# SSD chunk loop: decay rows double-buffered through the idle square buffer and prefetched earlier, with the D-skip scaling moved to the scalar engine

A Trainium2 kernel in raw Bass, reviewed for correctness before it was run.

## The reference

~~~python
import math
import jax, jax.numpy as jnp
from jax import lax
import numpy as np
D_MODEL = 1024
BATCH = 1
SEQ = 512
DEPTH = 2
DEC_BATCH = 1
DEC_SEQ = 32
PAST_LEN = 256
CHUNK = 64
PLE_DIM = 256
EPS = 1e-6
GM_CHUNK = 128
GM_GROUPS = 8
GM_DIM = D_MODEL
GM_GDIM = GM_DIM // GM_GROUPS
SSM_HEADS = 16
SSM_HEAD_DIM = 64
SSM_DIM = SSM_HEADS * SSM_HEAD_DIM
SSM_GROUPS = 2
SSM_STATE = 128
SSM_CONV = 4
SSM_CONV_DIM = SSM_DIM + 2 * SSM_GROUPS * SSM_STATE
RET_HEADS = 8
RET_DK = 128
RET_DV = 256
RET_QK = RET_HEADS * RET_DK
RET_V = RET_HEADS * RET_DV
ROPE_BASE = 10000.0
D_FF = 2816
FFN_CONV = 3
IN0 = 2 * GM_DIM + SSM_DIM + SSM_CONV_DIM + SSM_HEADS
MIX0 = GM_DIM + SSM_DIM
IN1 = 2 * RET_QK + 2 * RET_V
SPLIT0 = (GM_DIM, 2 * GM_DIM, 2 * GM_DIM + SSM_DIM, 2 * GM_DIM + SSM_DIM + SSM_CONV_DIM)
SPLIT1 = (RET_QK, 2 * RET_QK, 2 * RET_QK + RET_V)
kernel_name = 'chunk_causal_gmlp_ssd_retention_convffn_step'
def rmsnorm(x, g):
    xf = x.astype(jnp.float32)
    y = xf * lax.rsqrt(jnp.mean(xf * xf, axis=-1, keepdims=True) + EPS)
    return (y * g.astype(jnp.float32)).astype(x.dtype)
def causal_dwconv(x, buf, w, b):
    width = w.shape[0]
    length = x.shape[1]
    xp = jnp.concatenate([buf.astype(x.dtype), x], axis=1)
    y = b.astype(x.dtype)
    for k in range(width):
        y = y + w[k] * xp[:, k:k + length]
    return y, xp[:, length:]
def gmlp_mix(u, v, v_gain, w_s, b_s):
    bsz, length, _ = u.shape
    n = min(length, GM_CHUNK)
    u = jax.nn.gelu(u)
    v = rmsnorm(jax.nn.gelu(v).reshape(bsz, length, GM_GROUPS, GM_GDIM), v_gain.reshape(GM_GROUPS, GM_GDIM))
    pos = jnp.arange(n)
    mask = (pos[None, :] // CHUNK) <= (pos[:, None] // CHUNK)
    w = jnp.where(mask[None], w_s[:, :n, :n], 0.0).astype(v.dtype)
    vc = v.reshape(bsz, length // n, n, GM_GROUPS, GM_GDIM)
    s = jnp.einsum('gij,bcjgd->bcigd', w, vc) + b_s[:, :n].T[None, None, :, :, None].astype(v.dtype)
    return u * s.reshape(bsz, length, GM_DIM), v.reshape(bsz, length, GM_DIM)
def ssd_scan(x, dt, a, bm, cm, h0):
    f32 = jnp.float32
    bsz, length = x.shape[:2]
    t_len = min(length, CHUNK)
    nc = length // t_len
    r = SSM_HEADS // SSM_GROUPS
    xs = (x * dt[..., None]).astype(f32).reshape(bsz, nc, t_len, SSM_GROUPS, r, SSM_HEAD_DIM)
    da = (dt.astype(f32) * a.astype(f32)).reshape(bsz, nc, t_len, SSM_GROUPS, r)
    bc = bm.astype(f32).reshape(bsz, nc, t_len, SSM_GROUPS, SSM_STATE)
    cc = cm.astype(f32).reshape(bsz, nc, t_len, SSM_GROUPS, SSM_STATE)
    cs = jnp.cumsum(da, axis=2)
    tril = jnp.tril(jnp.ones((t_len, t_len), bool))[None, None, :, :, None, None]
    seg = cs[:, :, :, None] - cs[:, :, None, :]
    lmat = jnp.exp(jnp.where(tril, seg, -jnp.inf))
    cb = jnp.einsum('bctgn,bcsgn->bctsg', cc, bc)
    y_diag = jnp.einsum('bctsg,bctsgr,bcsgrp->bctgrp', cb, lmat, xs)
    decay_to_end = jnp.exp(cs[:, :, -1:] - cs)
    chunk_states = jnp.einsum('bctgn,bctgr,bctgrp->bcgrpn', bc, decay_to_end, xs)
    chunk_decay = jnp.exp(cs[:, :, -1])
    def step(h, inp):
        st, dec = inp
        return h * dec[..., None, None] + st, h
    h_init = h0.astype(f32).reshape(bsz, SSM_GROUPS, r, SSM_HEAD_DIM, SSM_STATE)
    h_last, h_prev = lax.scan(step, h_init, (jnp.moveaxis(chunk_states, 1, 0), jnp.moveaxis(chunk_decay, 1, 0)))
    h_prev = jnp.moveaxis(h_prev, 0, 1)
    y_off = jnp.einsum('bctgn,bcgrpn,bctgr->bctgrp', cc, h_prev, jnp.exp(cs))
    y = (y_diag + y_off).reshape(bsz, length, SSM_HEADS, SSM_HEAD_DIM)
    return y, h_last.reshape(bsz, SSM_HEADS, SSM_HEAD_DIM, SSM_STATE).astype(h0.dtype)
def mamba_mix(z, xbc, dt_raw, conv_buf, h0, conv_w, conv_b, dt_bias, a_log, d_skip, norm_g):
    bsz, length = z.shape[:2]
    xbc, new_buf = causal_dwconv(xbc, conv_buf, conv_w, conv_b)
    xbc = jax.nn.silu(xbc)
    xh, bm, cm = jnp.split(xbc, [SSM_DIM, SSM_DIM + SSM_GROUPS * SSM_STATE], axis=-1)
    xh = xh.reshape(bsz, length, SSM_HEADS, SSM_HEAD_DIM)
    bm = bm.reshape(bsz, length, SSM_GROUPS, SSM_STATE)
    cm = cm.reshape(bsz, length, SSM_GROUPS, SSM_STATE)
    dt = jax.nn.softplus((dt_raw + dt_bias).astype(jnp.float32))
    a = -jnp.exp(a_log.astype(jnp.float32))
    y, h_last = ssd_scan(xh, dt, a, bm, cm, h0)
    y = (y + d_skip.astype(jnp.float32)[:, None] * xh.astype(jnp.float32)).reshape(bsz, length, SSM_DIM).astype(z.dtype)
    y = rmsnorm(y * jax.nn.silu(z), norm_g)
    return y, new_buf, h_last
def rope(x, pos):
    half = x.shape[-1] // 2
    inv = ROPE_BASE ** (-jnp.arange(half, dtype=jnp.float32) / half)
    ang = pos.astype(jnp.float32)[:, None] * inv[None]
    cos = jnp.cos(ang)[None, :, None, :]
    sin = jnp.sin(ang)[None, :, None, :]
    xf = x.astype(jnp.float32)
    x1, x2 = xf[..., :half], xf[..., half:]
    return jnp.concatenate([x1 * cos - x2 * sin, x1 * sin + x2 * cos], axis=-1)
def retention(q, k, v, s0):
    f32 = jnp.float32
    bsz, length = q.shape[:2]
    t_len = min(length, CHUNK)
    nc = length // t_len
    lg = jnp.log(1.0 - 2.0 ** (-5.0 - jnp.arange(RET_HEADS, dtype=f32)))
    qc = q.reshape(bsz, nc, t_len, RET_HEADS, RET_DK)
    kc = k.reshape(bsz, nc, t_len, RET_HEADS, RET_DK)
    vc = v.astype(f32).reshape(bsz, nc, t_len, RET_HEADS, RET_DV)
    t = jnp.arange(t_len, dtype=f32)
    diff = t[:, None] - t[None, :]
    dmat = jnp.where(diff[None] >= 0, jnp.exp(lg[:, None, None] * jnp.maximum(diff, 0.0)[None]), 0.0)
    scores = jnp.einsum('bcthd,bcshd->bchts', qc, kc) * dmat[None, None]
    y_intra = jnp.einsum('bchts,bcshe->bcthe', scores, vc)
    q_decay = jnp.exp(lg[None, :] * (t[:, None] + 1.0))
    k_decay = jnp.exp(lg[None, :] * (t_len - 1.0 - t)[:, None])
    chunk_kv = jnp.einsum('bcthd,th,bcthe->bchde', kc, k_decay, vc)
    chunk_decay = jnp.exp(lg * t_len)
    def step(s, kv):
        return s * chunk_decay[None, :, None, None] + kv, s
    s_last, s_prev = lax.scan(step, s0.astype(f32), jnp.moveaxis(chunk_kv, 1, 0))
    s_prev = jnp.moveaxis(s_prev, 0, 1)
    y_inter = jnp.einsum('bcthd,bchde,th->bcthe', qc, s_prev, q_decay)
    y = (y_intra + y_inter).reshape(bsz, length, RET_HEADS, RET_DV)
    return y, s_last.astype(s0.dtype)
def head_norm(y, g):
    mu = jnp.mean(y, axis=-1, keepdims=True)
    var = jnp.mean(jnp.square(y - mu), axis=-1, keepdims=True)
    yn = (y - mu) * lax.rsqrt(var + EPS)
    return yn.reshape(y.shape[0], y.shape[1], RET_V) * g.astype(jnp.float32)
def retention_mix(h, s0, pos, w_in, w_out, norm_g):
    bsz, length = h.shape[:2]
    proj = h @ w_in
    q, k, v, g = jnp.split(proj, SPLIT1, axis=-1)
    q = rope(q.reshape(bsz, length, RET_HEADS, RET_DK), pos)
    k = rope(k.reshape(bsz, length, RET_HEADS, RET_DK), pos) * (RET_DK ** -0.5)
    v = v.reshape(bsz, length, RET_HEADS, RET_DV)
    y, s_last = retention(q, k, v, s0)
    y = head_norm(y, norm_g).astype(h.dtype)
    return (jax.nn.silu(g) * y) @ w_out, s_last
def conv_ffn(h, buf, w_gate, w_up, conv_w, conv_b, w_down):
    g = h @ w_gate
    u = h @ w_up
    g, new_buf = causal_dwconv(g, buf, conv_w, conv_b)
    return (jax.nn.silu(g) * u) @ w_down, new_buf
def trunk(x, p, ssm_conv_buf, ssm_h, ret_s, ffn_bufs, pos0, weights):
    (norm_mix, norm_ffn, norm_ple, norm_final, l0_w_in, gm_v_gain, gm_w_s, gm_b_s,
     ssm_conv_w, ssm_conv_b, ssm_dt_bias, ssm_a_log, ssm_d, ssm_norm, l0_w_out,
     l1_w_in, ret_norm, l1_w_out, ffn_w_gate, ffn_w_up, ffn_conv_w, ffn_conv_b,
     ffn_w_down, ple_w_gate, ple_w_proj) = weights
    length = x.shape[1]
    pos = pos0 + jnp.arange(length)
    new_ffn = []
    for i in range(DEPTH):
        h = rmsnorm(x, norm_mix[i])
        if i % 2 == 0:
            proj = h @ l0_w_in
            u, v, z, xbc, dt_raw = jnp.split(proj, SPLIT0, axis=-1)
            ya, gm_v = gmlp_mix(u, v, gm_v_gain, gm_w_s, gm_b_s)
            yb, ssm_conv_buf, ssm_h = mamba_mix(z, xbc, dt_raw, ssm_conv_buf, ssm_h, ssm_conv_w, ssm_conv_b,
                                                ssm_dt_bias, ssm_a_log, ssm_d, ssm_norm)
            x = x + jnp.concatenate([ya, yb], axis=-1) @ l0_w_out
        else:
            yc, ret_s = retention_mix(h, ret_s, pos, l1_w_in, l1_w_out, ret_norm)
            x = x + yc
        h = rmsnorm(x, norm_ffn[i])
        yf, fb = conv_ffn(h, ffn_bufs[i], ffn_w_gate[i], ffn_w_up[i], ffn_conv_w[i], ffn_conv_b[i], ffn_w_down[i])
        new_ffn.append(fb)
        x = x + yf
        gate = jax.nn.sigmoid(rmsnorm(x, norm_ple[i]) @ ple_w_gate[i])
        x = x + gate * (p[i] @ ple_w_proj[i])
    x = rmsnorm(x, norm_final)
    return x, gm_v, ssm_conv_buf, ssm_h, ret_s, jnp.stack(new_ffn)
def setup_inputs(seed: int = 0) -> dict:
    key = jax.random.key(seed)
    keys = iter(jax.random.split(key, 48))
    f32 = jnp.float32
    def nrm(shape, scale):
        return jax.random.normal(next(keys), shape, f32) * scale
    def gain(shape):
        return 1.0 + 0.02 * jax.random.normal(next(keys), shape, f32)
    dt0 = jnp.exp(jax.random.uniform(next(keys), (SSM_HEADS,), f32, math.log(1e-3), math.log(1e-1)))
    return {
        'x_prompt': nrm((BATCH, SEQ, D_MODEL), 1.0),
        'x_sample': nrm((DEC_BATCH, DEC_SEQ, D_MODEL), 1.0),
        'state_ssm_conv': nrm((DEC_BATCH, SSM_CONV - 1, SSM_CONV_DIM), 1.0),
        'state_ssm': nrm((DEC_BATCH, SSM_HEADS, SSM_HEAD_DIM, SSM_STATE), 0.1),
        'state_ret': nrm((DEC_BATCH, RET_HEADS, RET_DK, RET_DV), 0.1),
        'state_ffn_conv': nrm((DEPTH, DEC_BATCH, FFN_CONV - 1, D_FF), 1.0),
        'p_prompt': nrm((DEPTH, BATCH, SEQ, PLE_DIM), 1.0),
        'p_sample': nrm((DEPTH, DEC_BATCH, DEC_SEQ, PLE_DIM), 1.0),
        'norm_mix': gain((DEPTH, D_MODEL)),
        'norm_ffn': gain((DEPTH, D_MODEL)),
        'norm_ple': gain((DEPTH, D_MODEL)),
        'norm_final': gain((D_MODEL,)),
        'l0_w_in': nrm((D_MODEL, IN0), D_MODEL ** -0.5),
        'gm_v_gain': gain((GM_DIM,)),
        'gm_w_s': nrm((GM_GROUPS, GM_CHUNK, GM_CHUNK), GM_CHUNK ** -0.5),
        'gm_b_s': gain((GM_GROUPS, GM_CHUNK)),
        'ssm_conv_w': nrm((SSM_CONV, SSM_CONV_DIM), SSM_CONV ** -0.5),
        'ssm_conv_b': nrm((SSM_CONV_DIM,), 0.02),
        'ssm_dt_bias': dt0 + jnp.log(-jnp.expm1(-dt0)),
        'ssm_a_log': jnp.log(jax.random.uniform(next(keys), (SSM_HEADS,), f32, 1.0, 16.0)),
        'ssm_d': gain((SSM_HEADS,)),
        'ssm_norm': gain((SSM_DIM,)),
        'l0_w_out': nrm((MIX0, D_MODEL), MIX0 ** -0.5),
        'l1_w_in': nrm((D_MODEL, IN1), D_MODEL ** -0.5),
        'ret_norm': gain((RET_V,)),
        'l1_w_out': nrm((RET_V, D_MODEL), RET_V ** -0.5),
        'ffn_w_gate': nrm((DEPTH, D_MODEL, D_FF), D_MODEL ** -0.5),
        'ffn_w_up': nrm((DEPTH, D_MODEL, D_FF), D_MODEL ** -0.5),
        'ffn_conv_w': nrm((DEPTH, FFN_CONV, D_FF), FFN_CONV ** -0.5),
        'ffn_conv_b': nrm((DEPTH, D_FF), 0.02),
        'ffn_w_down': nrm((DEPTH, D_FF, D_MODEL), D_FF ** -0.5),
        'ple_w_gate': nrm((DEPTH, D_MODEL, D_MODEL), D_MODEL ** -0.5),
        'ple_w_proj': nrm((DEPTH, PLE_DIM, D_MODEL), PLE_DIM ** -0.5),
    }
def reference(x_prompt, x_sample, state_ssm_conv, state_ssm, state_ret, state_ffn_conv, p_prompt, p_sample,
              norm_mix, norm_ffn, norm_ple, norm_final, l0_w_in, gm_v_gain, gm_w_s, gm_b_s,
              ssm_conv_w, ssm_conv_b, ssm_dt_bias, ssm_a_log, ssm_d, ssm_norm, l0_w_out,
              l1_w_in, ret_norm, l1_w_out, ffn_w_gate, ffn_w_up, ffn_conv_w, ffn_conv_b,
              ffn_w_down, ple_w_gate, ple_w_proj):
    weights = (norm_mix, norm_ffn, norm_ple, norm_final, l0_w_in, gm_v_gain, gm_w_s, gm_b_s,
               ssm_conv_w, ssm_conv_b, ssm_dt_bias, ssm_a_log, ssm_d, ssm_norm, l0_w_out,
               l1_w_in, ret_norm, l1_w_out, ffn_w_gate, ffn_w_up, ffn_conv_w, ffn_conv_b,
               ffn_w_down, ple_w_gate, ple_w_proj)
    bp = x_prompt.shape[0]
    dtp = x_prompt.dtype
    zero_ssm_conv = jnp.zeros((bp, SSM_CONV - 1, SSM_CONV_DIM), dtp)
    zero_ssm = jnp.zeros((bp, SSM_HEADS, SSM_HEAD_DIM, SSM_STATE), state_ssm.dtype)
    zero_ret = jnp.zeros((bp, RET_HEADS, RET_DK, RET_DV), state_ret.dtype)
    zero_ffn = jnp.zeros((DEPTH, bp, FFN_CONV - 1, D_FF), dtp)
    y_prompt, _, ssm_conv_p, ssm_p, ret_p, ffn_p = trunk(
        x_prompt, p_prompt, zero_ssm_conv, zero_ssm, zero_ret, zero_ffn, 0, weights)
    y_sample, gm_v_s, ssm_conv_s, ssm_s, ret_s, ffn_s = trunk(
        x_sample, p_sample, state_ssm_conv, state_ssm, state_ret, state_ffn_conv, PAST_LEN, weights)
    return (y_prompt, y_sample, ssm_conv_p, ssm_conv_s, ssm_p, ssm_s, ret_p, ret_s, ffn_p, ffn_s, gm_v_s)
_drawn_inputs = setup_inputs
def setup_inputs(seed=0):
    import zlib
    import numpy as np
    out = dict(_drawn_inputs(seed))
    spreads = {}
    factors = {'norm_ple': 64.0,
     'norm_final': 8.277,
     'gm_v_gain': 8.204,
     'gm_b_s': 5.669,
     'ssm_d': 15.583,
     'ssm_norm': 3.506,
     'ret_norm': 28.275,
     'ffn_conv_b': 4.93,
     'norm_ffn': 2.737}
    for name, (base, spread) in spreads.items():
        noise = np.random.default_rng([zlib.crc32(name.encode()), seed]).standard_normal(out[name].shape)
        drawn = base * np.exp(spread * noise) if base else spread * noise
        out[name] = __import__('jax').numpy.asarray(drawn.astype(out[name].dtype))
    for name, factor in factors.items():
        out[name] = (out[name] * factor).astype(out[name].dtype)
    return out
~~~

## The kernel before

This version passed the check below.

Parts that the change does not touch are left out, as marked.

~~~python
import numpy as np
P = 128
TP, TS = 512, 32
T = TP + TS
HALF = 256
D = 1024
KD = D // P
D_FF = 2816
FT = D_FF // P
FFN_PARTS = (8, 8, 6)
GROUPS = 8
SH, SP_, SN = 16, 64, 128
XBC = (SH * SP_ + 2 * 2 * SN) // P
RH, RDK, RDV = 8, 128, 256
PAST = 256
CH = 128
NC = TP // CH
EPS = 1e-6
RING = 4
VT = (NC + 1) * P
VEC = {}
_at = 0
# ... lines 23 to 27 left out
NVEC = _at
# ... lines 29 to 77 left out
def build(nc, A, O):
# ... lines 79 to 81 left out
    F = mybir.dt.float32
    R = mybir.dt.float32r
    ACT = mybir.ActivationFunctionType
    ALU = mybir.AluOpType
    AX = mybir.AxisListType
    ds = bass.ds
    PH, NSLABS = phases()
    ORDER = [PH[t[0]] for t in phase_table()]
# ... lines 90 to 97 left out
    DT_GROUP = PH["v"].g0 + KD
    ctx = ExitStack()
    with ctx:
        def sb(name, cols, dt=F):
            return ctx.enter_context(nc.sbuf_tensor(name, [P, cols], dt))
        sems = {}
        def sem(name):
            if name not in sems:
                sems[name] = ctx.enter_context(nc.semaphore(name))
# ... lines 107 to 112 left out
        ARENA = 15200
# ... lines 114 to 117 left out
        SLAB = 8 * P
# ... lines 119 to 133 left out
        a_row = sb("a_row", SH)
        conv_state = sb("conv_state", XBC * 3)
        conv_tail = sb("conv_tail", XBC * 6)
        w_dt = sb("w_dt", 8 * SH)
        w_dt_both = sb("w_dt_both", 2 * KD * SH, R)
        w_dt_hi, w_dt_lo = (w_dt_both.rearrange("p (k j h) -> p j k h", k=KD, j=2)[:, j, :, :] for j in range(2))
        rstd_root = sq[:, 0:T]
        r_tok, zeros = eps_pad[:, 1:NC + 2], eps_pad[:, NC + 2:2 * NC + 3]
        class Region:
# ... lines 143 to 147 left out
                assert self.at <= ARENA, self.at
                return v
        V_OVER = GROUPS * VT - KD * T
        bc_tok = arena[:, 0:512]
        NP_ = (NC + 1) * SH
        xbc = arena[:, V_OVER:V_OVER + XBC * T]
        r = Region(V_OVER)
        v_buf = r.take(3 * T)
        v_sq = r.take(2 * VT)
        gain_rows = r.take(D)
        p_a, p_b, p_c = (r.take(NP_) for _ in range(3))
        assert r.at <= V_OVER + XBC * T
        temps = V_OVER + XBC * T
        r = Region(temps)
        xpad = r.take(2 * (T + 6))
        conv = r.take(2 * (T + 3))
        w_spatial, bs_rows = r.take(D), r.take(D)
        dt_t = r.take(T)
        r = Region(temps)
        y_run, xs, xsd, mix = (r.take(n) for n in (D, D, D, 4 * 512))
        z_buf = arena[:, temps:temps + 2 * T]
        s_prompt, s_sample = r.take(D), r.take(D)
        (dt_b, da, cs, dte, etot, p_d) = (r.take(NP_) for _ in range(6))
        cs_t = v_sq[0:SH, 0:T]
        ecs_t = v_sq[0:SH, VT:VT + T]
        cs_rows = nc.dram_tensor("cs_rows", (SH, T), F, kind="Internal").ap()
        ecs_rows = nc.dram_tensor("ecs_rows", (SH, T), F, kind="Internal").ap()
        ms_v = ssq[:, 0:(NC + 1) * GROUPS]
        ya = sq
        r = Region()
        gpad = r.take(2 * (T + 4))
        facc = r.take(2 * (T + 2))
        fsg = r.take(2 * T)
        fsgr = r.take(2 * T)
        hid = r.take(2 * T)
        p_proj = r.take(KD * T)
        p_raw = p_proj[:, 0:2 * T]
        gate_t = r.take(2 * T)
        TABLES = r.at
        cos_q, sin_q, cos_k, sin_k = (r.take(T) for _ in range(4))
        dmat = r.take(RH * CH)
        qdec = r.take(RH * CH)
        r = Region()
        k_t, q_t, qd, rot, rot_sw = (r.take(T) for _ in range(5))
        v_t, g_s = r.take(2 * T), r.take(2 * T)
        k_tok = r.take((NC + 1) * RDK)
        rv_tok = r.take((NC + 1) * RDV)
        sc = r.take(NC * CH + TS)
        s_hist = r.take(NC * RDV)
        s_in, s_out = r.take(RDV), r.take(RDV)
        yn = r.take((NC + 1) * RDV)
        stats, mv, sd = r.take((NC + 1) * 6), r.take((NC + 1) * 2), r.take(NC + 1)
        assert r.at <= TABLES
        proj = ctx.enter_context(nc.psum_tensor("proj", [P, 4, 512], F))
        Q = ctx.enter_context(nc.psum_tensor("Q", [P, 4, 512], F))
# ... lines 203 to 208 left out
        def part(buf, n, lo, size, pitch=T):
            if isinstance(n, int):
                return buf[:, n * pitch + lo:n * pitch + lo + size]
            return buf[:, ds((n * pitch + lo).v, size)]
        def col(table, n):
            return vec[:, ds((n + VEC[table]).v, 1)] if not isinstance(n, int) else vec[:, VEC[table] + n:VEC[table] + n + 1]
        def two(ap):
            return ap.rearrange("p (a b) -> p a b", a=2)
        def four(ap):
            return ap.rearrange("p (a b) -> p a b", a=4)
        def out_prompt(g, rows=P):
# ... lines 220 to 223 left out
        NORMS = ("n_in", "n_yb", "n_ffn0", "n_ple0", "n_mix1", "n_ffn1", "n_ple1", "n_out")
        RISES = {"hi": KD, "lo": KD, "sq": KD, "ssq": KD, "zero": 1, "ms": 1, "root": 1, "rstd": 1}
# ... lines 226 to 261 left out
        def split_high(act, s):
# ... lines 263 to 265 left out
            c = slot * SLAB
            nc.scalar.activation(w_hi[:, c:c + width], w_raw[:, c:c + width], ACT.Copy).then_inc(w_hi_done, 1)
        def split_ahead(act, ph, n):
            s = n + ph.s0
# ... lines 270 to 282 left out
        def act_root(act, name):
            act.wait_ge(nsem("ms"), ncount(name, "ms", 1))
            nc.scalar.activation(rstd_root[:, 0:HALF], Q[:, 2, 0:HALF], ACT.Sqrt, bias=eps[:, 0:1], scale=1.0 / D)
            nc.scalar.activation(rstd_root[:, HALF:T], Q[:, 3, 0:HALF + TS], ACT.Sqrt, bias=eps[:, 0:1],
                                 scale=1.0 / D).then_inc(nsem("root"), 1)
        def dve_rstd(dve, name):
            dve.wait_ge(nsem("root"), ncount(name, "root", 1))
# ... lines 290 to 296 left out
        def act_square(act, name, n, src):
            q = n.mod(2)
            if n.k or n.c >= 2:
                act.wait_ge(nsem("ssq"), ncount(name, "ssq", n + -1))
            nc.scalar.activation(sq[:, q * T:(q + 1) * T], src, ACT.Square).then_inc(nsem("sq"), 1)
        def dve_operand(dve, name, n, src):
            gain, ops = NORM[name]
# ... lines 304 to 312 left out
        def pool_square(pool, name, n):
            q = n.mod(2)
            pool.wait_ge(nsem("sq"), ncount(name, "sq", n + 1))
            if n.k or n.c >= 1:
                pool.wait_ge(nsem("ssq"), ncount(name, "ssq", n))
# ... lines 318 to 330 left out
        NORM = {"n_in": ("mix0", 0), "n_yb": ("ssm_norm", 1), "n_ffn0": ("ffn0", 0), "n_ple0": ("ple0", 0),
                "n_mix1": ("mix1", 1), "n_ffn1": ("ffn1", 1), "n_ple1": ("ple1", 1)}
        HID = (1, 0)
        Y_POOL = 3
        LAST_TILE = KD - 1
        HALVES = ((0, HALF, (0, 1)), (HALF, HALF + TS, (2, 3, 4)))
        U_FIRST = 4
        DECAY_AT = 6
        V_RAW = 3
        ARRIVAL = (0, 2, 4, 1, 6, 3, 5, 7)
        PAIRED_AT = 4
        V_TURNED = {5: (2, 3), 6: (4,), 7: (5, 6)}
        V_SQUARED = ((), (), (0,), (), (1,), (2, 3), (4,), (5, 6))
        V_GAINED = ((), (), (), (0,), (1,), (2, 3), (4,), (5,))
        WARM = 8
        V_SCALED = {1: (0, 1, 2), 3: (3, 4, 5), 4: (6, 7)}
        SSD_PIECES = ((2, 1, 1, 4),) + ((3, 1, 2, 5),) * (NC - 1) + ((3, 1, 2, 6),)
        SSD_AHEAD = 3
        FRESH = 1
        SSD_MIXED = ((), (), (3,), (), (6,))
        SSD_END = ((1,), (2,), (4,), (5,), (7,))
        LAYER = ("n_ffn0", "n_ffn1")
        PLE = ("n_ple0", "n_ple1")
        N_CONSTS = 6
# ... lines 355 to 365 left out
        def _(sp):
            def load(dst, src):
                sp.dma_start(dst, src).then_inc(consts_in, 16)
            def weights(name, done=0, only=None):
                ph = PH[name]
                def one(n):
                    s = n + ph.s0
                    slot = s.mod(RING)
                    if s.k or s.c >= RING:
                        sp.wait_ge(w_lo_done, (s + (1 - RING)).v)
                    src = A["w_" + ph.name][ds(n.v, 1), :, :] if n.k else A["w_" + ph.name][n.c:n.c + 1, :, :]
                    sp.dma_start(w_raw[:, slot * SLAB:slot * SLAB + ph.width],
                                 src.rearrange("a p w -> (a p) w")).then_inc(w_loaded[slot], 16)
                if only is not None:
                    one(At(only))
                elif done:
                    for n in range(done, ph.slabs):
                        one(At(n))
                else:
                    each(sp, ph.slabs, one)
            def store(dst, src):
                sp.dma_start(dst, src).then_inc(stored, 16)
            def first(n):
                sp.dma_start(w_raw[:, n * SLAB:(n + 1) * SLAB],
                             A["w_v"][n:n + 1, :, :].rearrange("a p w -> (a p) w")).then_inc(w_loaded[n], 16)
            half = SLAB // 2
            sp.dma_start(w_raw[:, 0:half], A["w_v"][0, :, 0:half]).then_inc(sem("w_half"), 16)
            sp.dma_start(vec[:, :], A["vec"]).then_inc(sem("vec_in"), 16)
            sp.dma_start(w_raw[:, half:SLAB], A["w_v"][0, :, half:SLAB]).then_inc(w_loaded[0], 16)
            for k in range(1, KD, 2):
                sp.dma_start(x[:, k * T:(k + 1) * T], A["x"][:, k * T:(k + 1) * T]).then_inc(sem(f"x_in{k}"), 16)
                if k == 1:
                    first(1)
            load(ones[:, :], A["ones"])
            load(ident[:, :], A["ident"])
            first(2)
            first(3)
            sp.dma_start(gain_rows, A["gain_rows"]).then_inc(sem("gain_in"), 16)
            for dst, name in ((tri, "tri"), (head_rows, "head_rows"), (conv_state, "conv_state"),
                              (ffn_state, "ffn_state")):
                load(dst[:, :], A[name])
            for dst, name in ((w_spatial, "w_spatial"), (bs_rows, "bs_rows")):
                sp.dma_start(dst, A[name]).then_inc(sem("gm_in"), 16)
            sp.dma_start(s_sample, A["ssm_state"]).then_inc(sem("s_in_loaded"), 16)
            weights("v", RING)
            weights("u")
            weights("xbc")
            sp.wait_ge(sem("cs_kept"), 16)
            sp.wait_ge(sem("gm_ya"), 2 * GROUPS)
            def rows_in(p, b):
                c, rows = (NC, TS) if p == 0 else (p - 1, CH)
                if p:
                    sp.wait_ge(sem("y_mm"), 4 * p - 3 + b)
                dst = four(mix[:, b * 512:(b + 1) * 512])[0:rows, :, 0:rows]
                src = cs_rows[4 * b:4 * b + 4, c * CH:c * CH + rows].unsqueeze(0).broadcast_to([rows, 4, rows])
                sp.dma_start(dst, src).then_inc(sem(f"rows_in{b}"), 16)
            def decays_in(p):
                c, rows = (NC, TS) if p == 0 else (p - 1, CH)
                if p:
                    sp.wait_ge(sem("y_stored"), 2 * p)
                else:
                    sp.wait_ge(sem("ecs_kept"), 16)
                    sp.wait_ge(sem("x_silu"), XBC)
                for odd in range(2):
                    dst = y_run[odd * SP_:(odd + 1) * SP_, :].rearrange("p (f t) -> p f t", f=KD)[:, :, 0:rows]
                    src = ecs_rows.rearrange("(f two) t -> two f t", two=2)[odd, :, c * CH:c * CH + rows]
                    sp.dma_start(dst, src.unsqueeze(0).broadcast_to([SP_, KD, rows])).then_inc(sem("decays_in"), 16)
            for b in range(4):
                rows_in(0, b)
            weights("outa")
            weights("z", only=0)
            decays_in(0)
            for p in range(NC + 1):
                if p < NC:
                    for b in range(4):
                        rows_in(p + 1, b)
                for n in SSD_MIXED[p] + SSD_END[p]:
                    weights("z", only=n)
                if FRESH <= p < NC:
                    decays_in(p + 1)
            for name in ("outb", "gu00"):
                weights(name)
            sp.wait_ge(sem("conv_tailed"), XBC)
            store(O["conv_tail"], conv_tail[:, :])
            sp.wait_ge(sem("s_new"), 4 * (NC + 1) - 2)
            store(O["ssm_prompt"], s_prompt)
            store(O["ssm_sample"], s_sample)
            for name in ("down00", "gu01"):
                weights(name)
            for layer in range(2):
                if layer:
                    weights("heads_a")
                    weights("ret_a")
                    weights("heads_b")
                    weights("ret_b")
                    weights("gu10")
                    weights("down10")
                    weights("gu11")
                weights(f"down{layer}1")
                weights(f"gu{layer}2")
                weights(f"down{layer}2")
                weights(f"pp{layer}")
                weights(f"gate{layer}")
            sp.wait_ge(sem("f_tailed"), 2 * FT)
            store(O["ffn_tail"], ffn_tail[:, :])
            for half, (lo, size, chunks) in enumerate(HALVES):
                for k in range(Y_POOL + 1, KD):
                    sp.wait_ge(sem("y_out"), half * (KD - Y_POOL) + k - Y_POOL + 1)
                    store(part(O["y"], k, lo, size), part(p_proj, k, lo, size))
            sp.wait_ge(stored, 16 * (4 + 2 * KD))
            sp.wait_ge(sem("gm_v_out"), 16)
        @block.gpsimd
        def _(pool):
# ... lines 479 to 568 left out
        def _(act):
            def run(dst, src, f, signal=None, **kw):
                ins = nc.scalar.activation(dst, src, f, **kw)
                if signal:
                    ins.then_inc(sem(signal), 1)
                return ins
            def phase(name, job=None, per=4, peel=0, late=None):
# ... lines 576 to 598 left out
            for j, k in enumerate(ARRIVAL):
                act.wait_ge(sem(f"x_in{k}"), 16)
                run(part(op_hi[0], k, 0, T), part(x, k, 0, T), ACT.Copy, scale=col("mix0", k)).then_inc(nsem("hi"), 1)
                if j == 1:
                    act.wait_ge(w_loaded[0], 16)
                    nc.scalar.activation(w_hi[:, half:SLAB], w_raw[:, half:SLAB], ACT.Copy).then_inc(w_hi_done, 1)
                if j == PAIRED_AT:
                    split_high(act, At(1))
# ... lines 607 to 635 left out
            for n in range(KD):
# ... lines 637 to 641 left out
                if n == 1:
                    act.wait_ge(sem("gm_sum"), GROUPS)
                    run(ms_v, ms_v, ACT.Sqrt, "gm_root", bias=eps[:, 0:1], scale=1.0 / P)
                    act.wait_ge(consts_in, 16 * N_CONSTS)
# ... lines 646 to 657 left out
                if n == 5:
# ... lines 659 to 661 left out
                    act.wait_ge(sem("ecs_turned"), 1)
                    act.dma_start(ecs_rows, ecs_t).then_inc(sem("ecs_kept"), 16)
                    run(dte, dte, ACT.Exp)
                    run(etot, etot, ACT.Exp, "decays")
                if n == 5:
                    act.wait_ge(sem("gm_vn"), GROUPS)
                    tok = v_tok[0:TS, :].rearrange("p (g e) -> p g e", g=GROUPS)
                    act.dma_start(O["gm_v"].rearrange("p (g e) -> p g e", g=GROUPS), tok[:, :, TP:VT])\
# ... lines 670 to 672 left out
            def conv_first(n):
# ... lines 674 to 677 left out
                act.wait_ge(sem("x_pad"), n + 1)
                act.wait_ge(tile_read, PH["xbc"].g0 + n + 1)
                run(conv[:, q * (T + 3):(q + 1) * (T + 3)], xpad[:, at:at + T + 3], ACT.Identity, "x_tap",
                    bias=col("ssm_b", n), scale=col("ssm_w", n))
            def conv_out(n):
                q = n % 2
                act.wait_ge(sem("x_steps"), n * 4 + 4)
                tail = xpad[:, q * (T + 6) + TP - TS:(q + 1) * (T + 6)].rearrange("p (a b) -> p a b", a=2)
                run(part(conv_tail, n, 0, 6, 6).rearrange("p (a b) -> p a b", a=2), tail[:, :, TS:TS + 3], ACT.Copy,
                    "conv_tailed")
                at = q * (T + 3)
                run(part(xbc, n, 0, TP), conv[:, at:at + TP], ACT.Silu)
                run(part(xbc, n, TP, TS), conv[:, at + TP + 3:at + T + 3], ACT.Silu, "x_silu")
            def decay(p, b):
                c, rows = (NC, TS) if p == 0 else (p - 1, CH)
                m = four(mix[0:rows, b * 512:(b + 1) * 512])[:, :, 0:rows]
                act.wait_ge(sem(f"rows_in{b}"), 16 * (p + 1))
                if not p:
                    act.wait_ge(sem("cs_copied"), 1)
                for j in range(4):
                    h = c * SH + 4 * b + j
                    ins = run(m[:, j, :], m[:, j, :], ACT.Relu, bias=cs[0:rows, h:h + 1], scale=-1.0)
                ins.then_inc(sem("gaps"), 1)
                act.wait_ge(sem("gaps"), 4 * p + b + 1)
                run(m, m, ACT.Exp, "decayed", scale=-1.0)
            act.wait_ge(sem("cs_kept"), 16)
            late = KD - U_FIRST
            for n in range(XBC):
                split_ahead(act, PH["xbc"], At(n))
                conv_first(n)
                if n <= GROUPS - late:
                    ya_high(late - 1 + n)
                if n:
                    conv_out(n - 1)
                if n == DECAY_AT:
                    for b in range(4):
                        decay(0, b)
            conv_out(XBC - 1)
            def chunk(p, rows):
                c = NC if p == 0 else p - 1
                act.wait_ge(sem("x_turned"), 3 * p + 3)
                q2 = Q[0:rows, 2, :]
                if rows == CH:
                    run(bc_tok[0:rows, :], q2, ACT.Copy, "x_copied")
                else:
                    run(bc_tok[0:rows, 0:256], q2[:, 0:256], ACT.Copy)
                    run(two(bc_tok[0:rows, 256:512])[:, :, 0:rows], two(q2[:, 256:512])[:, :, 0:rows], ACT.Copy,
                        "x_copied")
                if p:
                    decay(p, 2)
                    decay(p, 3)
                for n in SSD_MIXED[p] if p else (0,):
                    split_ahead(act, PH["outa"], At(n))
                if p < NC:
                    decay(p + 1, 0)
                    decay(p + 1, 1)
                for n in SSD_END[p]:
                    split_ahead(act, PH["outa"], At(n))
            for p in range(NC + 1):
                chunk(p, TS if p == 0 else CH)
            def z_job(n):
                q = n.mod(2)
                act.wait_ge(tile_read, (n + (PH["z"].g0 + 1)).v)
                zb = z_buf[:, q * T:(q + 1) * T]
                run(zb, zb, ACT.Silu, "z_silu")
                act.wait_ge(sem("yb_made"), (n + 1).v)
                act_operand(act, "n_yb", n, part(xbc, n, 0, T))
            phase("z", z_job, late=LAST_TILE)
            act_root(act, "n_yb")
            def outb_job(n):
                act.wait_ge(sem("outb_added"), (n + 1).v)
                act_operand(act, "n_ffn0", n, part(x, n, 0, T))
            phase("outb", outb_job)
            act_root(act, "n_ffn0")
            run(token[:, 1:2], eps[:, :], ACT.Silu)
            for layer in range(2):
                if layer:
                    def turn1(h):
                        hh = h + 0
                        act.wait_ge(sem("r_kturn"), (h + 1).v)
                        act.dma_start(s_in, A["ret_state"][ds(h.v, 1), :, :].rearrange("a p e -> (a p) e") if h.k else
                                      A["ret_state"][h.c, :, :]).then_inc(sem("s_in_ret"), 16)
                        run(k_tok[:, 0:NC * RDK], Q[:, 2, :], ACT.Copy, "r_ktok", scale=col("kdec", hh))
                    def turn2(h):
                        act.wait_ge(sem("r_vturn"), (h + 1).v)
                        tok = rv_tok.rearrange("p (c e) -> p c e", c=NC + 1)
                        run(tok[:, 0:NC, 0:P], four(Q[:, 0, :]), ACT.Copy)
                        run(tok[:, 0:NC, P:RDV], four(Q[:, 3, :]), ACT.Copy, "r_vtok")
                    def turn4(h):
                        act.wait_ge(sem("r_state"), (h * 5 + 5).v)
# ... lines 768 to 865 left out
                def gate_high(n):
                    gain, ops = NORM[nxt]
                    act.wait_ge(sem("gate_added"), n + 1)
                    run(part(op_hi[ops], n, 0, T), part(x, n, 0, T), ACT.Copy, scale=col(gain, n)).then_inc(nsem("hi"), 1)
                def gate_job(n):
                    sigmoid(n)
                    act.wait_ge(sem("gate_added"), (n + (1 + layer * KD)).v)
                    act_square(act, nxt, n, part(x, n, 0, T))
                    if n.c < Y_POOL:
                        act.wait_ge(nsem("sq"), ncount(nxt, "sq", n + 1))
                        xg = part(x, n, 0, T)
                        run(xg, xg, ACT.Copy, "x_scaled", scale=col("final", n))
# ... lines 878 to 921 left out
        def _(pe):
# ... lines 923 to 956 left out
            def first_pair():
# ... lines 958 to 982 left out
                for j, k in enumerate(ARRIVAL):
                    pe.wait_ge(nsem("lo"), j + 1)
                    ins = products(0, w_hi, lo, (k,), last=j == KD - 1)
                ins.then_inc(tile_done, 1)
                products(1, w_hi, lo, ARRIVAL, last=True).then_inc(tile_done, 1)
            def late_low(n):
# ... lines 989 to 1071 left out
            def chunk(p, rows):
# ... lines 1073 to 1077 left out
                if p == 0:
                    pe.wait_ge(sem("x_silu"), XBC)
                    pe.wait_ge(sem("gm_ya"), 2 * GROUPS)
                for half in range(2):
                    if p:
                        if p == FRESH + 1:
                            pe.wait_ge(sem("y_stored"), 2 * p - 1 + half)
                        else:
                            pe.wait_ge(sem("y_sum"), (2 * p - 2 if p <= FRESH else 2 * p - 4) + half + 1)
                    for f in range(4):
                        last = nc.tensor.transpose(Q[0:rows, half, f * P:(f + 1) * P], cols(4 * half + f), ident[:, :])
                    last.then_inc(sem("x_turned"), 1)
                if p:
                    pe.wait_ge(sem("s_new"), 4 * p if p <= FRESH else 4 * p - 2)
                for g in range(2):
                    nc.tensor.transpose(Q[0:rows, 2, g * P:(g + 1) * P], cols(8 + g), ident[:, :])
# ... lines 1094 to 1292 left out
        def retention_dve(dve, scaled, add_to_x, group):
# ... lines 1294 to 1302 left out
            def turn1(h):
                over = lambda b: b.unsqueeze(1).broadcast_to([P, NC, CH])
                dve.wait_ge(sem("r_scores"), (h + 1).v)
                tt(four(sc[:, 0:TP]), four(Q[:, 0, :]), over(table(dmat, h)), mul).then_inc(sem("r_scd"), 1)
                tt(four(qd[:, 0:TP]), four(q_t[:, 0:TP]), over(table(qdec, h)), mul).then_inc(sem("r_scd"), 1)
                tt(qd[:, TP:T], q_t[:, TP:T], table(qdec, h)[:, 0:TS], mul).then_inc(sem("r_scd"), 1)
                dve.wait_ge(sem("r_kturn"), (h + 1).v)
# ... lines 1310 to 1414 left out
        def _(dve):
# ... lines 1416 to 1448 left out
            dve.wait_ge(nsem("zero"), 1)
            dve.wait_ge(nsem("sq"), 2)
            tt(ssq[:, :], sq[:, 0:T], sq[:, T:2 * T], add).then_inc(nsem("ssq"), 2)
            for k in range(2, KD):
                q = k % 2
                dve.wait_ge(nsem("sq"), k + 1)
                dve.wait_ge(nsem("ssq"), k)
                tt(ssq[:, :], ssq[:, :], sq[:, q * T:(q + 1) * T], add).then_inc(nsem("ssq"), 1)
            v_raw(1)
            v_raw(2)
# ... lines 1459 to 1486 left out
            steps = [0]
            def link(ins):
                steps[0] += 1
                ins.then_inc(sem("dt_steps"), 1)
                dve.wait_ge(sem("dt_steps"), steps[0])
            n_ = NC * SH
# ... lines 1493 to 1535 left out
            def ya_out(g):
                dve.wait_ge(sem("gm_s"), g + 1)
                dve.wait_ge(sem("u_gelu"), g + 1)
                if g >= 2:
                    dve.wait_ge(sem("gm_lo"), g - 1)
                at = (g % 2) * T
                q = 2 * (g % 2)
# ... lines 1543 to 1548 left out
            def ya_low(g):
                dve.wait_ge(sem("gm_hi"), g + 1)
                tt(part(op_lo[1], g, 0, T), ya[:, (g % 2) * T:(g % 2 + 1) * T], part(op_hi[1], g, 0, T), sub)\
                    .then_inc(sem("gm_lo"), 1)
            for n in range(KD):
                scaled(group("u", n), lambda c, w: part(u_g, n, c, w))
# ... lines 1555 to 1562 left out
                elif n == 1:
# ... lines 1564 to 1566 left out
                    dve.wait_ge(sem("gm_rms"), 1)
                elif n == 2:
                    dt_softplus()
                for g in V_SCALED.get(n, ()):
# ... lines 1571 to 1581 left out
            late = KD - U_FIRST
            for n in range(XBC):
                q = n % 2
                at = q * (T + 6)
                if n >= 2:
                    dve.wait_ge(sem("x_silu"), n - 1)
                scaled(group("xbc", n), lambda c, w: xpad[:, at + 3 + c + (3 if c else 0):at + 3 + c + (3 if c else 0) + w],
                       "x_steps")
                if late + n < GROUPS:
                    ya_out(late + n)
                acc = conv[:, q * (T + 3):(q + 1) * (T + 3)]
                dve.wait_ge(sem("x_tap"), n + 1)
                dve.wait_ge(tile_read, (group("xbc", n) + 1).v)
                for tap in range(1, 4):
                    dve.wait_ge(sem("x_steps"), n * 4 + tap)
                    stt(out=acc, in0=xpad[:, at + tap:at + tap + T + 3], scalar=col("ssm_w", n + tap * XBC), in1=acc,
                        op0=mul, op1=add).then_inc(sem("x_steps"), 1)
                if late + n <= GROUPS:
                    ya_low(late + n - 1)
            add_to_x(group("outa", 0), At(0))
            dve.wait_ge(sem("decays"), 1)
            dve.wait_ge(sem("s_in_loaded"), 16)
            def chunk(p, rows):
                c = NC if p == 0 else p - 1
                state = s_sample if p == 0 else s_prompt
                offs = 2 * p if p < FRESH else 2 * p - 2
                news = 4 * p if p <= FRESH else 4 * p - 2
                heads3 = lambda b: b[0:rows, :].rearrange("p (h q) -> p h q", q=SP_)
                per_head = lambda b, h0, nh, rows: b[0:rows, c * SH + h0:c * SH + h0 + nh].unsqueeze(2)\
                    .broadcast_to([rows, nh, SP_])
                if p:
                    dve.wait_ge(sem("y_mm"), 4 * p)
                for half in range(2):
                    dve.wait_ge(sem("x_turned"), 3 * p + half + 1)
                    tt(heads3(xs[:, half * 512:(half + 1) * 512]), heads3(Q[:, half, :]), per_head(dt_b, 8 * half, 8, rows),
                       mul).then_inc(sem("xs_done"), 1)
                dve.wait_ge(sem("x_copied"), p + 1)
                cb = two(bc_tok[0:rows, 256:512])[:, :, 0:rows]
                tt(cb, cb, tri[0:rows, 0:rows].unsqueeze(1).broadcast_to([rows, 2, rows]), mul)\
                    .then_inc(sem("cb_masked"), 1)
                def mixed(b):
                    dve.wait_ge(sem("decayed"), 4 * p + b + 1)
                    dve.wait_ge(sem("cb_masked"), p + 1)
                    m = four(mix[0:rows, b * 512:(b + 1) * 512])[:, :, 0:rows]
                    cb = bc_tok[0:rows, 256 + (b // 2) * P:256 + (b // 2) * P + rows]
                    tt(m, m, cb.unsqueeze(1).broadcast_to([rows, 4, rows]), mul).then_inc(sem("mixed"), 1)
                def off_scaled(g):
                    dve.wait_ge(sem("y_off"), offs + 2 - g)
                    dve.wait_ge(sem("decays_in"), 32 * (p + 1 if p < FRESH else p))
                    y = four(y_run[:, g * 512:(g + 1) * 512])[:, :, 0:rows]
                    tt(y, four(Q[:, 2 + g, :])[:, :, 0:rows], y, mul).then_inc(sem("y_scaled"), 1)
                mixed(0)
                mixed(1)
                if p != FRESH:
                    off_scaled(1)
                    off_scaled(0)
# ... lines 1638 to 1641 left out
                dve.wait_ge(sem("xs_done"), 2 * p + 2)
                tt(heads3(xsd), heads3(xs), per_head(dte, 0, SH, rows), mul).then_inc(sem("xsd_done"), 1)
                for n in SSD_MIXED[p]:
                    add_to_x(group("outa", n), At(n))
                if p != FRESH:
                    dve.wait_ge(sem("y_scaled"), offs + 2)
                for g in () if p == FRESH else range(2):
                    dve.wait_ge(sem("y_mm"), 4 * p + 2 * g + 2)
                    y = four(y_run[:, g * 512:(g + 1) * 512])[:, :, 0:rows]
                    tt(y, four(Q[:, g, :])[:, :, 0:rows], y, add).then_inc(sem("y_sum"), 1)
                for g in () if p == FRESH else (1, 0):
                    s3 = state[:, g * 512:(g + 1) * 512].rearrange("p (h q) -> p h q", q=SP_)
                    dve.wait_ge(sem("y_off"), offs + 2 - g)
                    tt(s3, s3, per_head(etot, 8 * g, 8, P), mul).then_inc(sem("s_new"), 1)
                for g in (1, 0):
                    dve.wait_ge(sem("st_mm"), 2 * p + 2 - g)
                    half = slice(g * 512, (g + 1) * 512)
                    if p == FRESH:
                        nc.vector.tensor_copy(state[:, half], Q[:, 2 + g, :]).then_inc(sem("s_new"), 1)
                    else:
                        dve.wait_ge(sem("s_new"), news + 2 - g)
                        tt(state[:, half], Q[:, 2 + g, :], state[:, half], add).then_inc(sem("s_new"), 1)
                for half in range(2):
                    if p == FRESH:
                        dve.wait_ge(sem("y_mm"), 4 * p + 2 * half + 2)
                    else:
                        dve.wait_ge(sem("y_sum"), offs + half + 1)
                    for f in range(4 * half, 4 * half + 4):
                        y = xbc[:, f * T + c * CH:f * T + c * CH + rows]
                        made = Q[:, half, (f % 4) * P:(f % 4) * P + rows] if p == FRESH else y_run[:, f * P:f * P + rows]
                        ins = stt(out=y, in0=y, scalar=col("ssm_d", f), in1=made, op0=mul, op1=add)
                    ins.then_inc(sem("y_stored"), 1)
                for n in SSD_END[p]:
                    add_to_x(group("outa", n), At(n))
            for p in range(NC + 1):
                chunk(p, TS if p == 0 else CH)
            dve.wait_ge(sem("y_stored"), 2 * (NC + 1))
            def z_body(n):
                q = n.mod(2)
                zb = z_buf[:, q * T:(q + 1) * T]
                scaled(group("z", n), lambda c, w: zb[:, c:c + w])
                dve.wait_ge(sem("z_silu"), (n + 1).v)
                tt(part(xbc, n, 0, T), part(xbc, n, 0, T), zb, mul).then_inc(sem("yb_made"), 1)
                dve_operand(dve, "n_yb", n, part(xbc, n, 0, T))
            each(dve, KD, z_body)
            dve_rstd(dve, "n_yb")
            def outb_body(n):
                scaled(group("outb", n), lambda c, w: z_buf[:, c:c + w])
                dve.wait_ge(tile_read, (group("outb", n) + 1).v)
                tt(part(x, n, 0, T), part(x, n, 0, T), z_buf[:, 0:T], add).then_inc(sem("outb_added"), 1)
                dve_operand(dve, "n_ffn0", n, part(x, n, 0, T))
            each(dve, KD, outb_body)
            for layer in range(2):
                if layer:
                    retention_dve(dve, scaled, add_to_x, group)
                    dve.wait_ge(sem("ret_stored"), 1 + 32 * RH)
                name = LAYER[layer]
                dve_rstd(dve, name)
# ... lines 1700 to 1702 left out
                for part_, nt in enumerate(FFN_PARTS):
                    gu = f"gu{layer}{part_}"
                    def gate_up(n, off=off, gu=gu):
                        t = n.div(2) + (off + layer * FT)
                        q = n.div(2).mod(2)
                        if n.mod(2) == 0:
# ... lines 1709 to 1718 left out
                            for tap in range(3):
# ... lines 1720 to 1725 left out
                                else:
                                    ins = stt(out=acc, in0=src, scalar=w, in1=acc, op0=mul, op1=add)
                                ins.then_inc(sem("f_steps"), 1)
                        else:
                            h = hid[:, q * T:(q + 1) * T]
# ... lines 1731 to 1777 left out
                if layer == 0:
                    dve_operand(dve, nxt, At(LAST_TILE), part(x, LAST_TILE, 0, T))
                    dve.wait_ge(nsem("sq"), ncount(nxt, "sq", KD))
                    dve.wait_ge(nsem("ssq"), ncount(nxt, "ssq", LAST_TILE))
                    q = LAST_TILE % 2
                    tt(ssq[:, :], ssq[:, :], sq[:, q * T:(q + 1) * T], add).then_inc(nsem("ssq"), 1)
            at = LAST_TILE % 2 * T
            q = (PH["gate1"].g0 + LAST_TILE) % 2
# ... lines 1786 to 1815 left out
            xt = part(x, LAST_TILE, lo, size)
            tt(sq[:, at + lo:at + lo + size], xt, xt, mul).then_inc(sem("last_sq"), 1)
            last_rstd(0)
            last_rstd(1)
            outputs(0, range(Y_POOL, KD))
            outputs(1, range(Y_POOL, KD))
def kernel(**inputs):
# ... lines 1823 to 1902 left out
    A = {n: nc.dram_tensor("in_" + n, v.shape, mybir.dt.float32, kind="ExternalInput").ap() for n, v in arrays.items()}
    O = {n: nc.dram_tensor("out_" + n, s, mybir.dt.float32, kind="ExternalOutput").ap() for n, s in outs.items()}
# ... lines 1905 to 1915 left out
~~~

## The change

The decay rows that scale the inter-chunk output are now loaded into two alternating buffers, the old `y_run` in the arena and the idle `sq` buffer. The sync engine can therefore fetch them ahead of the chunk that needs them, instead of waiting for the previous chunk to be stored. The skip term `ssm_d * x` moves to ScalarE as an in-place scaled copy once the transposes have read x. VectorE then finishes each half with one wide add instead of four `scalar_tensor_tensor` instructions.

~~~diff
--- before.py
+++ after.py
@@ -171,8 +171,10 @@
         cs_t = v_sq[0:SH, 0:T]
         ecs_t = v_sq[0:SH, VT:VT + T]
         cs_rows = nc.dram_tensor("cs_rows", (SH, T), F, kind="Internal").ap()
         ecs_rows = nc.dram_tensor("ecs_rows", (SH, T), F, kind="Internal").ap()
+        y_runs = (sq[:, 0:D], y_run)
+        Y_RUN = (0, None, 1, 0, 1)
         ms_v = ssq[:, 0:(NC + 1) * GROUPS]
         ya = sq
         r = Region()
         gpad = r.take(2 * (T + 4))
@@ -420,13 +422,16 @@
                 src = cs_rows[4 * b:4 * b + 4, c * CH:c * CH + rows].unsqueeze(0).broadcast_to([rows, 4, rows])
                 sp.dma_start(dst, src).then_inc(sem(f"rows_in{b}"), 16)
             def decays_in(p):
                 c, rows = (NC, TS) if p == 0 else (p - 1, CH)
-                if p:
-                    sp.wait_ge(sem("y_stored"), 2 * p)
+                if p == 0:
+                    sp.wait_ge(sem("ecs_kept"), 16)
+                    sp.wait_ge(sem("gm_lo"), GROUPS)
+                elif p == FRESH + 1:
+                    sp.wait_ge(sem("x_silu"), XBC)
                 else:
-                    sp.wait_ge(sem("ecs_kept"), 16)
-                    sp.wait_ge(sem("x_silu"), XBC)
+                    sp.wait_ge(sem("y_stored"), 2 * Y_RUN.index(Y_RUN[p]) + 2)
+                y_run = y_runs[Y_RUN[p]]
                 for odd in range(2):
                     dst = y_run[odd * SP_:(odd + 1) * SP_, :].rearrange("p (f t) -> p f t", f=KD)[:, :, 0:rows]
                     src = ecs_rows.rearrange("(f two) t -> two f t", two=2)[odd, :, c * CH:c * CH + rows]
                     sp.dma_start(dst, src.unsqueeze(0).broadcast_to([SP_, KD, rows])).then_inc(sem("decays_in"), 16)
@@ -434,16 +439,17 @@
                 rows_in(0, b)
             weights("outa")
             weights("z", only=0)
             decays_in(0)
+            decays_in(FRESH + 1)
             for p in range(NC + 1):
                 if p < NC:
                     for b in range(4):
                         rows_in(p + 1, b)
+                if p in (FRESH, FRESH + 2):
+                    decays_in(3 if p == FRESH else 4)
                 for n in SSD_MIXED[p] + SSD_END[p]:
                     weights("z", only=n)
-                if FRESH <= p < NC:
-                    decays_in(p + 1)
             for name in ("outb", "gu00"):
                 weights(name)
             sp.wait_ge(sem("conv_tailed"), XBC)
             store(O["conv_tail"], conv_tail[:, :])
@@ -725,8 +731,12 @@
                         "x_copied")
                 if p:
                     decay(p, 2)
                     decay(p, 3)
+                for f in range(KD):
+                    x_f = xbc[:, f * T + c * CH:f * T + c * CH + rows]
+                    ins = run(x_f, x_f, ACT.Copy, scale=col("ssm_d", f))
+                ins.then_inc(sem("x_skip"), 1)
                 for n in SSD_MIXED[p] if p else (0,):
                     split_ahead(act, PH["outa"], At(n))
                 if p < NC:
                     decay(p + 1, 0)
@@ -1605,8 +1615,9 @@
                 c = NC if p == 0 else p - 1
                 state = s_sample if p == 0 else s_prompt
                 offs = 2 * p if p < FRESH else 2 * p - 2
                 news = 4 * p if p <= FRESH else 4 * p - 2
+                y_run = None if p == FRESH else y_runs[Y_RUN[p]]
                 heads3 = lambda b: b[0:rows, :].rearrange("p (h q) -> p h q", q=SP_)
                 per_head = lambda b, h0, nh, rows: b[0:rows, c * SH + h0:c * SH + h0 + nh].unsqueeze(2)\
                     .broadcast_to([rows, nh, SP_])
                 if p:
@@ -1665,12 +1676,12 @@
                     if p == FRESH:
                         dve.wait_ge(sem("y_mm"), 4 * p + 2 * half + 2)
                     else:
                         dve.wait_ge(sem("y_sum"), offs + half + 1)
-                    for f in range(4 * half, 4 * half + 4):
-                        y = xbc[:, f * T + c * CH:f * T + c * CH + rows]
-                        made = Q[:, half, (f % 4) * P:(f % 4) * P + rows] if p == FRESH else y_run[:, f * P:f * P + rows]
-                        ins = stt(out=y, in0=y, scalar=col("ssm_d", f), in1=made, op0=mul, op1=add)
+                    dve.wait_ge(sem("x_skip"), p + 1)
+                    y = xbc[:, 4 * half * T:4 * (half + 1) * T].rearrange("p (f t) -> p f t", f=4)[:, :, c * CH:c * CH + rows]
+                    made = Q[:, half, :] if p == FRESH else y_run[:, half * 512:(half + 1) * 512]
+                    ins = tt(y, four(made)[:, :, 0:rows], y, add)
                     ins.then_inc(sem("y_stored"), 1)
                 for n in SSD_END[p]:
                     add_to_x(group("outa", n), At(n))
             for p in range(NC + 1):
~~~

## The check

The check is the build for the chip, then a run in the instruction-level simulator with its race detector on. The run must end, and the outputs must be finite and agree with the reference within bounds. The ways it can end:

A. it passes
B. a data race: two accesses to the same memory (SBUF, PSUM or DRAM) that nothing orders, a PSUM bank conflict among them
C. a semaphore race: a wait that different increments can meet, or an increment or clear that is not ordered with a wait and can change what the wait sees
D. deadlock or hang: instructions wait on each other for ever, whether the build finds the cycle, the simulator stops, or the run times out
E. NaN or inf turns up in an output or on the way
F. wrong values: finite, but they differ from the reference by more than the check allows
G. a read of memory that was never written or still holds another tile's data, or an access out of bounds
H. the build refuses the kernel: no space, an operand or instruction that the hardware rules do not allow, or a check of the builder such as low-precision accumulation
I. the chip stops the program with an error

## The review, before the run

**Buffers.** `sq` holds at least 2·T = 1088 columns, so `sq[:, 0:D]` fits. Its earlier tenant is `ya`. ACT reads `ya` for the high part, and `ya_low(g)` waits `gm_hi` g+1 before it increments `gm_lo`. So `sp.wait_ge(sem("gm_lo"), GROUPS)` covers every reader. The next tenant is the `n_yb` squares. Those come after `yb_made`, and DVE has by then waited `y_stored` 2·(NC+1). Safe.

The arena `y_run` overlaps `xpad`. Its first load is now `decays_in(2)`, which waits `x_silu` 12, the condition that the old first load used. Safe.

Reuse with `Y_RUN = (0, None, 1, 0, 1)`: chunk 3 takes `sq` and waits `y_stored` 2·0+2 = 2. Chunk 4 takes the arena and waits 2·2+2 = 6. Both are the end of the previous user. Safe.

**Skip term.** ACT has waited `x_turned` 3p+3, so PE has finished transposing this chunk's x tiles. Only tiles 0–7 are scaled; the B and C tiles are untouched. PE's wait on `x_silu` orders ACT's own Silu writes before these reads. `x_skip` rises once per chunk on the last of eight copies, and DVE waits p+1. Neighbouring chunks touch disjoint columns of `xbc`, although the DVE pattern is now strided.

**Shapes and numerics.** `y` and `four(made)[:, :, 0:rows]` are both [128, 4, rows]. Chunk 0 has c = 4, so columns 512–543. In chunk 1 the PSUM operand is the only one from PSUM. The arithmetic differs only in rounding.

**Deadlock.** `decays_in(3)` follows the `rows_in(2, b)` waits up to `y_mm` 8 and needs only chunk 0. `decays_in(4)` follows `y_mm` 16 and needs chunk 2. No new cycle appears. ACT reaches `x_skip` after decays that DVE already depended on.

**The `decays_in` semaphore.** This deserves the least trust. Every load posts two DMAs of 16 on one semaphore, and DVE's wait is unchanged: `32 * (p + 1 if p < FRESH else p)`. The thresholds are 32, 64, 96 and 128 for chunks 0, 2, 3 and 4.

Before the change, `decays_in(2)` waited `y_stored` 4, so DVE had already passed its wait for 32. Each pair was alone in flight.

Now SP runs `decays_in(0)` and then `decays_in(FRESH + 1)`. Only `x_silu` stands between them, and it says nothing about whether the first pair landed or whether DVE has passed its wait. Four DMAs worth 64 increments can be in flight while DVE waits for 32. Partial completions of the first pair plus some from the second can reach 32 while part of `sq` is still unwritten.

The Trainium skill's DMA page (DMA: Bandwidth & Descriptors) says that completion is not FIFO per issuing engine. It describes exactly this failure of two in-flight DMAs on one semaphore, and asks for one semaphore per in-flight slot.

The same happens at chunk 2. `decays_in(3)` is issued after `y_mm` 8 and `y_stored` 2. Neither implies that DVE has passed its wait for 64 or that pair 2 has landed. The wait for 64 can be met by a mix of pairs 2 and 3.

Chunk 3 is sound. `decays_in(4)` follows `y_mm` 16, which needs the last `mixed` of chunk 3. By the chunk's visible order that comes after `off_scaled` waited for 96. Chunk 4 waits for all 128.

The rest of the kernel avoids this pattern. `rows_in{b}` and `x_in{k}` give each separately awaited buffer its own semaphore, although many share the SP queue. `decays_in` should be split by buffer: with one semaphore for each entry of `y_runs`, only one pair would be in flight on either. The remaining doubt is whether the detector treats same-queue completions as ordered.

Chances: A 14%, B 6%, C 73%, D 2%, E 1%, F 2%, G 1%, H 1%, I 0%.

Forecast: C.

## The result

The version failed with a semaphore race.

~~~text
SemaphoreRace: DVE (I-14331) waits for semaphore $127 decays_in >= 32, which can be met by SP (I-171) (incremented it to 16), SP (I-172) (incremented it to 32) and also by SP (I-174) (incremented it to 48), SP (I-175) (incremented it to 64): on hardware the wait may pass after either.
~~~

## The repair

A later version passed the same check. Against the failing version:

~~~diff
--- before.py
+++ after.py
@@ -428,19 +428,19 @@
                     sp.wait_ge(sem("gm_lo"), GROUPS)
                 elif p == FRESH + 1:
                     sp.wait_ge(sem("x_silu"), XBC)
                 else:
                     sp.wait_ge(sem("y_stored"), 2 * Y_RUN.index(Y_RUN[p]) + 2)
                 y_run = y_runs[Y_RUN[p]]
                 for odd in range(2):
                     dst = y_run[odd * SP_:(odd + 1) * SP_, :].rearrange("p (f t) -> p f t", f=KD)[:, :, 0:rows]
                     src = ecs_rows.rearrange("(f two) t -> two f t", two=2)[odd, :, c * CH:c * CH + rows]
-                    sp.dma_start(dst, src.unsqueeze(0).broadcast_to([SP_, KD, rows])).then_inc(sem("decays_in"), 16)
+                    sp.dma_start(dst, src.unsqueeze(0).broadcast_to([SP_, KD, rows])).then_inc(sem(f"decays_in{Y_RUN[p]}"), 16)
             for b in range(4):
                 rows_in(0, b)
             weights("outa")
             weights("z", only=0)
             decays_in(0)
             decays_in(FRESH + 1)
             for p in range(NC + 1):
                 if p < NC:
                     for b in range(4):
@@ -1632,19 +1632,19 @@
                     .then_inc(sem("cb_masked"), 1)
                 def mixed(b):
                     dve.wait_ge(sem("decayed"), 4 * p + b + 1)
                     dve.wait_ge(sem("cb_masked"), p + 1)
                     m = four(mix[0:rows, b * 512:(b + 1) * 512])[:, :, 0:rows]
                     cb = bc_tok[0:rows, 256 + (b // 2) * P:256 + (b // 2) * P + rows]
                     tt(m, m, cb.unsqueeze(1).broadcast_to([rows, 4, rows]), mul).then_inc(sem("mixed"), 1)
                 def off_scaled(g):
                     dve.wait_ge(sem("y_off"), offs + 2 - g)
-                    dve.wait_ge(sem("decays_in"), 32 * (p + 1 if p < FRESH else p))
+                    dve.wait_ge(sem(f"decays_in{Y_RUN[p]}"), 32 if p <= FRESH + 1 else 64)
                     y = four(y_run[:, g * 512:(g + 1) * 512])[:, :, 0:rows]
                     tt(y, four(Q[:, 2 + g, :])[:, :, 0:rows], y, mul).then_inc(sem("y_scaled"), 1)
                 mixed(0)
                 mixed(1)
                 if p != FRESH:
                     off_scaled(1)
                     off_scaled(0)
                 mixed(2)
                 mixed(3)
~~~

## Which parts matter

Each of these was run through the same check:

- only the part of the repair at lines 437 to 437 (from `sp.dma_start(dst, src.unsqueeze(0).broadcast_to([SP_, KD, rows])).then`) of the failing version: deadlocked ("DeadlockException: Deadlock detected! / simulate(): machine quiescent with 49 timeline(s) still parked — deadlock: /   core 0 I-14331: parked on SemWait { wait: SyncWait { sync_type: semaphore, id: 248, ant_name: Some("decays_in"), wait_mode: sem_ge_imm, wait_value: Some(32), wait_reg: None }, receive_overhead_ns: 7 }")
- only the part of the repair at lines 1641 to 1641 (from `dve.wait_ge(sem("decays_in"), 32 * (p + 1 if p < FRESH else p))`) of the failing version: deadlocked ("DeadlockException: Deadlock detected! / simulate(): machine quiescent with 49 timeline(s) still parked — deadlock: /   core 0 I-14331: parked on SemWait { wait: SyncWait { sync_type: semaphore, id: 247, ant_name: Some("decays_in0"), wait_mode: sem_ge_imm, wait_value: Some(32), wait_reg: None }, receive_overhead_ns: 7 }")

## Why

**The fault.** `decays_in(p)` on SP starts two DMAs, one for each value of `odd`. In the failing version every one of them ends in `.then_inc(sem("decays_in"), 16)`. The change prefetches by calling `decays_in(0)` and `decays_in(FRESH + 1)` one after the other. All that separates them is `sp.wait_ge(sem("x_silu"), XBC)`, with XBC = 12.

That wait reports that ACT has finished the Silu outputs. It does not report that the first pair has landed, nor that DVE has passed its wait. It cannot imply the second, because DVE's chunk 0 comes after the same event: PE's chunk 0 runs `pe.wait_ge(sem("x_silu"), XBC)` before its x transposes, and DVE waits for that chunk's `x_turned`. So 64 increments can be in flight when DVE needs 32.

**The message.** DVE waits in `off_scaled` for `32 * (p + 1 if p < FRESH else p)`. This gives 32, 64, 96 and 128 for chunks 0, 2, 3 and 4, and chunk 1 skips the call. A threshold of 32 therefore belongs to chunk 0.

The semaphore starts from zero. I-171 and I-172 raise it to 16 and 32, which is the pair of `decays_in(0)`. I-174 and I-175 raise it to 48 and 64, which is the pair of `decays_in(2)`. Nothing orders the second pair after the wait, so "the wait may pass after either".

Before the change, `decays_in(2)`, `decays_in(3)` and `decays_in(4)` waited for `y_stored` 4, 6 and 8. DVE raises these after its waits of chunks 0, 2 and 3, so each pair was alone in flight.

**A second place, not named by the tool.** `decays_in(3)` is issued in SP's trip p = 1. It follows the `rows_in` waits up to `y_mm` 8 and the wait for `y_stored` 2. Neither says that DVE has passed chunk 2's wait for 64. By reading, pairs 2 and 3 mix in the same way. The tool reported only the first case, and no run shows this one alone.

**The repair.** SP now posts to `decays_in{Y_RUN[p]}`, one semaphore per buffer. DVE waits on the same name for 32 (chunks 0 and 2) or 64 (chunks 3 and 4).

- On `decays_in0`, chunk 3's pair is issued only after `y_stored` 2. DVE raises that at the end of chunk 0, after its wait for 32.
- On `decays_in1`, chunk 4's pair is issued only after `y_stored` 6, the end of chunk 2.

So while DVE waits, only the pair it needs can be in flight on that semaphore. This is a cure and not a silenced check: the full count again means that this buffer's own data has landed. It also removes the second place.

**The parts.** Both changed lines are needed.

- With only the SP line, SP, earlier in the code, posts to `decays_in0` and `decays_in1`. DVE, later, waits for `decays_in` >= 32, which no line increments.
- With only the DVE line, SP still posts to `decays_in`, and DVE waits for `decays_in0` >= 32, which no line increments.

Both deadlocks are a half-done rename and not a cycle. The new thresholds belong to the rename too, since each semaphore now ends at 64 and the old 96 and 128 could never be met.

**Not involved.** The second buffer in `sq`, the reuse waits through `Y_RUN.index`, the ACT skip copies with `x_skip`, and the wide `tt` add all stand unchanged in the version that passed.

**Not settled.** The evidence does not show how far apart the two pairs are issued in time. Nor does it show whether issuing `decays_in(2)` after a wait that covers DVE's chunk 0 wait would have been enough. That alternative is not run, and it would leave chunk 2's wait for 64 open.

## On a chip

It could do harm: by the Trainium skill's DMA page, each of up to 16 DMA engines posts its own +1 and completion is not FIFO across them, so eight engines that finish all four DMAs already give 32 while the other eight have delivered nothing. DVE would then scale part of chunk 0's inter-chunk output with what `sq` still holds from `ya`, a finite wrong value and no error. This rests on that page and the code; no chip run is shown.

## The review in hindsight

The review was right in letter and cause. The deciding step was to ask what orders the second pair against DVE's wait for the first: "Only `x_silu` stands between them, and it says nothing about whether the first pair landed or whether DVE has passed its wait." It then put numbers on it, "Four DMAs worth 64 increments can be in flight while DVE waits for 32", which are the very numbers of the message.

Two habits led there. It compared the new issue condition with the old one (`y_stored` 4) and saw that the old wait had also protected the semaphore, not only the buffer. And it checked buffer reuse and semaphore reuse separately: the `Y_RUN.index` waits make the buffers safe and leave the shared count open.

Its proposed split by buffer is the repair that passed. Its stated doubt, whether the detector counts completions on one queue as ordered, is answered by the message for these two pairs on one semaphore: it does not.

The chunk 2 finding follows from the printed waits but was never reported by the tool, so it remains a reading.

## What to carry to other kernels

When a load is moved earlier to prefetch, check its completion semaphore as well as its buffer: the wait that was removed may have been what kept two transfers from counting on one semaphore. For each wait value, list every increment that can be in flight at that moment. If increments beyond the needed ones are among them and can land before the needed ones, issue order on one queue does not help: give each buffer in flight its own semaphore, or hold the later load back until the wait has passed. With a semaphore per buffer, still check that a buffer's next load is issued only after the wait for its previous one. Change the posting line, the waiting line and the thresholds together, since either line alone deadlocked here.
